# A change to a kernel

A Trainium2 kernel in raw Bass. Each change is traced through the code before it is run; then its result is given, and at the end why.

## The inputs

From the reference program:

~~~python
D_MODEL = 1024
BATCH = 1
SEQ = 512
DEPTH = 1
ATT_HEADS = 8
ATT_KV_HEADS = 2
ATT_HEAD_DIM = 64
ATT_GROUP = ATT_HEADS // ATT_KV_HEADS
ATT_WIDTH = ATT_HEADS * ATT_HEAD_DIM
ATT_KV_WIDTH = ATT_KV_HEADS * ATT_HEAD_DIM
WINDOW = 128
ATT_BLOCK = 128
DN_HEADS = 4
DN_HEAD_DIM = 128
DN_WIDTH = DN_HEADS * DN_HEAD_DIM
CONV_WIDTH = 4
DN_CHUNK = 64
D_MIX = ATT_WIDTH + DN_WIDTH
IN_SPLITS = (ATT_WIDTH, ATT_KV_WIDTH, ATT_KV_WIDTH, 3 * DN_WIDTH, DN_HEADS, DN_HEADS, DN_WIDTH)
D_IN_PROJ = ATT_WIDTH + 2 * ATT_KV_WIDTH + 4 * DN_WIDTH + 2 * DN_HEADS
PEER_HEADS = 8
N_KEYS = 128
N_EXPERTS = N_KEYS * N_KEYS
PEER_QDIM = 128
PEER_HALF = PEER_QDIM // 2
PEER_TOPK = 16
PEER_TOKEN_BLOCK = 128
EPS = 1e-6
kernel_name = "hybrid_swa_sink_gdn_peer_block"
_drawn_inputs = setup_inputs
def setup_inputs(seed: int = 0) -> dict:
    key = jax.random.key(seed)
    ks = jax.random.split(key, 20)
    L = DEPTH
    nrm = jax.random.normal
    dt = jnp.exp(jax.random.uniform(ks[9], (L, DN_HEADS), minval=jnp.log(1e-3), maxval=jnp.log(1e-1)))
    return {
        "x": nrm(ks[0], (BATCH, SEQ, D_MODEL), jnp.float32),
        "norm_mix_g": 1.0 + 0.02 * nrm(ks[1], (L, D_MODEL), jnp.float32),
        "w_in": nrm(ks[2], (L, D_MODEL, D_IN_PROJ), jnp.float32) * D_MODEL ** -0.5,
        "att_q_norm_g": 1.0 + 0.02 * nrm(ks[3], (L, ATT_HEAD_DIM), jnp.float32),
        "att_k_norm_g": 1.0 + 0.02 * nrm(ks[4], (L, ATT_HEAD_DIM), jnp.float32),
        "att_sinks": nrm(ks[5], (L, ATT_HEADS), jnp.float32),
        "att_out_norm_g": 1.0 + 0.02 * nrm(ks[6], (L, ATT_WIDTH), jnp.float32),
        "dn_conv_w": nrm(ks[7], (L, CONV_WIDTH, 3 * DN_WIDTH), jnp.float32) * CONV_WIDTH ** -0.5,
        "dn_a_log": jnp.log(jax.random.uniform(ks[8], (L, DN_HEADS), minval=1.0, maxval=16.0)),
        "dn_dt_bias": dt + jnp.log(-jnp.expm1(-dt)),
        "dn_out_norm_g": 1.0 + 0.02 * nrm(ks[10], (L, DN_HEAD_DIM), jnp.float32),
        "w_out": nrm(ks[11], (L, D_MIX, D_MODEL), jnp.float32) * D_MIX ** -0.5,
        "norm_ffn_g": 1.0 + 0.02 * nrm(ks[12], (L, D_MODEL), jnp.float32),
        "peer_w_q": nrm(ks[13], (L, D_MODEL, PEER_HEADS * PEER_QDIM), jnp.float32) * D_MODEL ** -0.5,
        "peer_sub_keys": nrm(ks[14], (L, PEER_HEADS, 2, N_KEYS, PEER_HALF), jnp.float32) * PEER_HALF ** -0.5,
        "peer_u": nrm(ks[15], (L, N_EXPERTS, D_MODEL), jnp.float32) * D_MODEL ** -0.5,
        "peer_v": nrm(ks[16], (L, N_EXPERTS, D_MODEL), jnp.float32) * D_MODEL ** -0.5,
    }
def setup_inputs(seed=0):
    import zlib
    import numpy as np
    out = dict(_drawn_inputs(seed))
    spreads = {}
    factors = {'att_q_norm_g': 4.441,
     'att_k_norm_g': 5.587,
     'att_sinks': 3.416,
     'att_out_norm_g': 4.938,
     'dn_out_norm_g': 7.314,
     'norm_ffn_g': 8.0,
     'peer_w_q': 4.865,
     'peer_sub_keys': 4.872,
     'peer_u': 5.362,
     'peer_v': 4.868}
    for name, (base, spread) in spreads.items():
        noise = np.random.default_rng([zlib.crc32(name.encode()), seed]).standard_normal(out[name].shape)
        drawn = base * np.exp(spread * noise) if base else spread * noise
        out[name] = jnp.asarray(drawn.astype(out[name].dtype))
    for name, factor in factors.items():
        out[name] = (out[name] * factor).astype(out[name].dtype)
    return out
~~~

## The kernel

This version passes the check below. Parts that the changes do not touch are left out, as marked.

~~~python
from contextlib import ExitStack
import concourse.bass as bass
from concourse import mybir
P = 128
T = 512
TB = T // P
D = 1024
KD = D // P
EPS = 1e-6
HD = 64
NH = 8
NKV = 2
GRP = NH // NKV
ATT = NH * HD
# ... lines 15 to 35 left out
EARLY = 80
NU = 4
TD = T - P
# ... lines 39 to 56 left out
        self.banks, self.done, self.taken = banks, done, taken
# ... lines 58 to 71 left out
    def wait_full(self, eng, name):
        eng.wait_ge(self.done, self.n(name) + 1)
# ... lines 74 to 76 left out
class Tensors:
    pass
class Memory:
    def __init__(self, nc):
        self.nc, self.live = nc, {}
    def take(self, name, shape, dt=F32, at_end=False):
        size = 4
        for n in shape[1:]:
            size *= n
        size = -(-size // 64) * 64
        at = -(-self.nc.sbuf_base // 64) * 64
        gaps = []
        for a, b in sorted(self.live.values()) + [(self.nc.sbuf_usable_end // 64 * 64, 0)]:
            if a - at >= size:
                gaps.append((at, a - size))
            at = max(at, b)
        assert gaps, (name, size, self.live)
        at = gaps[-1][1] if at_end else gaps[0][0]
        self.live[name] = (at, at + size)
        return self.nc.alloc_sbuf_tensor_at(name, shape, dt, offset=at)
    def over(self, name, shape, under, dt=F32, at=0):
        return self.nc.alloc_sbuf_tensor_at(name, shape, dt, offset=self.live[under][0] + at)
    def keep(self, under, size):
        at = self.live[under][0]
        self.live[under + "_kept"] = (at, at + size)
    def drop(self, *names):
        for name in names:
            del self.live[name]
    def local(self, ctx):
        def sb(name, shape, dt=F32):
            t = self.take(name, shape, dt)
            ctx.callback(self.drop, name)
            return t
# ... lines 110 to 147 left out
def input_projection(nc, m, ps, sem, x, norm_mix_g, w_in, conv_w, a_log, dt_bias, q_norm_g, k_norm_g):
# ... lines 149 to 163 left out
    w_hi, w_lo, pads = sem("w_in_hi"), sem("w_in_lo"), sem("conv_pads")
    convd, silud, done = sem("conv_done"), sem("silu_done"), sem("proj_done")
# ... lines 166 to 169 left out
    banks = Banks(ps, done, {"act": sem("proj_by_act"), "dve": sem("proj_by_dve")})
# ... lines 171 to 199 left out
    with ExitStack() as ctx:
        sb = m.mem.local(ctx)
# ... lines 202 to 208 left out
        wh = sb("w_hi", [P, 2, KD, zc], F32R)
        wl = sb("w_lo", [P, 2, KD, zc], F32R)
# ... lines 211 to 226 left out
        with nc.Block() as block:
# ... lines 228 to 372 left out
            def _(dve):
# ... lines 374 to 379 left out
                def x_low(b):
                    for half in range(2):
# ... lines 382 to 384 left out
                        nc.vector.tensor_tensor(xl[v], banks.bank(g)[:].rearrange("p (k t) -> p k t", k=4),
                                                xh[v].bitcast(F32), ALU.subtract).then_inc(banks.taken["dve"], 1)
# ... lines 387 to 476 left out
            def _(pe):
                def three_passes(bank, lh, ll, rh, rl):
# ... lines 479 to 482 left out
                    t.then_inc(done, 1)
# ... lines 484 to 490 left out
                def tok_turn(i):
                    pe.wait_ge(silud, i + 1)
                    for j in range(2):
# ... lines 494 to 498 left out
                        t.then_inc(done, 1)
                pe.wait_ge(made, ident_ready)
                for what, b in first:
                    if what == "xT":
                        pe.wait_ge(normed, b + 1)
                        for half in range(2):
# ... lines 505 to 510 left out
                            t.then_inc(done, 1)
# ... lines 512 to 515 left out
                for n, c in enumerate(order):
# ... lines 517 to 530 left out
                    if n in (8, 9):
                        for i in range(4):
# ... lines 533 to 538 left out
                            t.then_inc(done, 1)
                for b in range(TB):
# ... lines 541 to 545 left out
                    t.then_inc(done, 1)
                    banks.wait_free(pe, ("attk", b))
                    nc.tensor.transpose(banks.bank(("attk", b))[:, 0:P], kn[:, b, :], m.ident[:]).then_inc(done, 1)
                tok_turn(NCONV - 1)
def prepare_mixers(nc, m, ps, sem, sinks, att_out_g, w_att_in, w_out):
    done, vlink, alink = sem("prep_done"), sem("prep_dve"), sem("prep_act")
# ... lines 552 to 560 left out
    banks = Banks(ps[0:5], done, {"act": sem("prep_by_act"), "dve": sem("prep_by_dve")})
# ... lines 562 to 584 left out
    with ExitStack() as ctx:
        sb = m.mem.local(ctx)
# ... lines 587 to 606 left out
        with nc.Block() as block:
            @block.sync
            def _(sp):
# ... lines 610 to 613 left out
                sp.dma_start(m.w_raw[0][:, 0:KD // 2], w[:, 0:KD // 2, 0:T]).then_inc(w_att_in[0], 16)
                sp.wait_ge(pv_done, TB)
                sp.dma_start(m.w_raw[1][:, 0:KD // 2], w[:, 0:KD // 2, T:]).then_inc(w_att_in[1], 16)
            @block.tensor
            def _(pe):
# ... lines 619 to 666 left out
                nc.tensor.matmul(banks.bank("gcol")[:, 16:32], m.chunk_ones[:], gflat,
                                 start=True, stop=True).then_inc(done, 1)
                for b in range(TB):
# ... lines 670 to 673 left out
                    t.then_inc(done, 1)
                def level_0_turn(b):
# ... lines 676 to 680 left out
                    t.then_inc(done, 1)
                for b in range(TB):
                    for g in ("kk", "qkT"):
# ... lines 684 to 688 left out
                        t.then_inc(done, 1)
# ... lines 690 to 693 left out
                for l in LV:
                    for b in range(TB):
# ... lines 696 to 699 left out
                        t.then_inc(done, 1)
# ... lines 701 to 704 left out
                    for b in range(TB):
# ... lines 706 to 708 left out
                        for z, lhs, rhs in (("Z", WT, X), ("ZT", X, WT)):
# ... lines 710 to 713 left out
                            t.then_inc(done, 1)
# ... lines 715 to 718 left out
                for b in range(TB):
                    banks.wait_taken(pe, ("ZT", b, 5))
                    pe.wait_ge(tok_scaled, DN)
                    for q in range(P // CH):
# ... lines 723 to 727 left out
                        t.then_inc(done, 1)
# ... lines 729 to 734 left out
                    t.then_inc(done, 1)
            @block.scalar
            def _(act):
# ... lines 738 to 743 left out
                def pT_copies(b):
                    for i in range(4):
# ... lines 746 to 751 left out
                        nc.scalar.activation(out[:, :, lo:], src[:, :, lo:], ACT.Copy).then_inc(p_out, 1)
# ... lines 753 to 765 left out
                for l in LV:
                    for b in range(TB):
# ... lines 768 to 771 left out
                        nc.scalar.activation(WT[:, b], h4(banks.bank(g)[:]), ACT.Copy).then_inc(banks.taken["act"], 1)
# ... lines 773 to 777 left out
                for b in range(TB):
                    for q in range(P // CH):
                        g = ("wT", b, q)
                        banks.wait_full(act, g)
                        nc.scalar.activation(m.wT[:, b, :, q * CH:(q + 1) * CH],
                                             banks.bank(g)[:, 0:DN * CH].rearrange("p (h c) -> p h c", h=DN),
                                             ACT.Copy).then_inc(banks.taken["act"], 1)
# ... lines 785 to 818 left out
            def _(dve):
# ... lines 820 to 854 left out
                nc.vector.tensor_tensor(gc[:, 1], gc[:, 1], gc[:, 0], ALU.subtract).then_inc(cols, 1)
# ... lines 856 to 866 left out
                def start(b):
                    dve.wait_ge(level_0_in, b + 1)
                    nc.vector.tensor_tensor(X[:, b], idb, lev[:, 0, b], ALU.subtract).then_inc(x0, 1)
# ... lines 870 to 890 left out
                for l in LV:
                    for b in range(TB):
                        banks.wait_full(dve, ("ZT", b, l))
                        if l < 5:
                            nc.vector.tensor_tensor(X[:, b], X[:, b], h4(banks.bank(("Z", b, l))[:]),
                                                    ALU.subtract).then_inc(banks.taken["dve"], 1)
                        nc.vector.tensor_tensor(XT[:, b], XT[:, b], h4(banks.bank(("ZT", b, l))[:]),
                                                ALU.subtract).then_inc(banks.taken["dve"], 1)
# ... lines 899 to 915 left out
def recurrence(nc, m, ps, sem, wa_in, w_out_in, w_q_in, w_out, w_q, dn_out_g, x):
# ... lines 917 to 920 left out
    banks = Banks(ps[4:8], filled, {"dve": sem("fill_by_dve")})
# ... lines 922 to 934 left out
    with ExitStack() as ctx:
        sb = m.mem.local(ctx)
# ... lines 937 to 950 left out
        with nc.Block() as block:
            @block.sync
            def _(sp):
                sp.dma_start(dg[:], dn_out_g[0:1, :].broadcast_to([P, DH])).then_inc(dg_in, 16)
                v = w_out[0].rearrange("(k p) n -> p k n", p=P)
                sp.dma_start(m.acc[:], x[0].rearrange("(b p) d -> p b d", p=P)).then_inc(w_out_in[1], 16)
                for i in range(2):
                    sp.dma_start(m.w_raw[i][:, KA:], v[:, KA:, i * T:(i + 1) * T]).then_inc(w_out_in[i], 16)
                v = w_q[0].rearrange("(k p) n -> p k n", p=P)
                for i in range(2):
                    sp.wait_ge(wa_lo, KA * (i + 1))
                    sp.dma_start(m.w_raw[i][:, 0:KA], v[:, i * KA:(i + 1) * KA, 0:T]).then_inc(w_q_in[0], 16)
# ... lines 963 to 1014 left out
            def _(dve):
# ... lines 1016 to 1027 left out
                def att_low(b):
                    g = ("attT", b)
                    dve.wait_ge(att_hi, b + 1)
                    nc.vector.tensor_tensor(atl[:, :, b * P:(b + 1) * P], k4(banks.bank(g)[:]),
                                            ath[:, :, b * P:(b + 1) * P].bitcast(F32),
                                            ALU.subtract).then_inc(banks.taken["dve"], 1)
                def w_low(i):
                    dve.wait_ge(wa_hi, i + 1)
                    for k in range(KA):
                        nc.vector.tensor_tensor(wal[:, i, k, :], m.w_raw[i][:, k, :], wah[:, i, k, :].bitcast(F32),
                                                ALU.subtract).then_inc(wa_lo, 1)
# ... lines 1039 to 1044 left out
                for c in range(NC):
                    b, q = c // 2, c % 2
                    r = slice(q * CH, (q + 1) * CH)
                    if c:
# ... lines 1049 to 1051 left out
                        nc.vector.tensor_tensor(vnew[r], m.u[r, b], r4(bV[:])[r], ALU.subtract).then_inc(v_new, 1)
# ... lines 1053 to 1071 left out
                    if c == FIRST_C + 1:
                        dve.wait_ge(w_out_in[1], 2 * 16)
# ... lines 1074 to 1088 left out
            def _(act):
                for tb in range(TB):
                    g = ("attT", tb)
                    banks.wait_full(act, g)
                    nc.scalar.activation(ath[:, :, tb * P:(tb + 1) * P], k4(banks.bank(g)[:]),
                                         ACT.Copy).then_inc(att_hi, 1)
                for i in range(2):
                    act.wait_ge(wa_in[i], 16)
                    nc.scalar.activation(wah[:, i], m.w_raw[i][:, 0:KA], ACT.Copy).then_inc(wa_hi, 1)
                for c in range(NC):
# ... lines 1099 to 1101 left out
                    nc.scalar.activation(ot[r, b, :], bO[q][r, :], ACT.Copy).then_inc(o_out, 1)
# ... lines 1103 to 1107 left out
class Selection:
# ... lines 1109 to 1114 left out
        at = [0]
# ... lines 1116 to 1157 left out
        at, before = 0, 0
# ... lines 1159 to 1167 left out
    def part(self, dve, b, part):
# ... lines 1169 to 1213 left out
        elif part == 6:
# ... lines 1215 to 1220 left out
            nc.vector.tensor_tensor(self.best[:], self.best[:], self.bc(self.zsum[:].unsqueeze(2), TOPK),
                                    ALU.subtract).then_inc(self.subbed, 1)
# ... lines 1223 to 1239 left out
        elif part == 9:
# ... lines 1241 to 1246 left out
            link(nc.vector.tensor_tensor(self.column[:], self.flat(self.posf), self.column[:], ALU.subtract))
# ... lines 1248 to 1251 left out
        elif part == 12:
# ... lines 1253 to 1258 left out
            if b:
                t.then_inc(self.pairs_ready, 1)
            else:
# ... lines 1262 to 1268 stand in the diff
    g_in, squares, scale, normed = sem("ffn_gain_in"), sem("h_squares"), sem("h_scale"), sem("h_normed")
    banks = Banks(ps, done, {"act": sem("out_by_act"), "dve": sem("out_by_dve")})
    KO = ATT // P
    TH = T // 2
# ... lines 1273 to 1286 left out
            banks.add(g, ("act", "dve")[g[2] % 2 and not g[1]] if g[0] == "q" else "dve")
    def k4(ap):
        return ap.rearrange("p (k t) -> p k t", k=4)
    def part(t, b, half):
# ... lines 1291 to 1300 stand in the diff
        raw = [m.w_raw[0][:, KO:], m.w_raw[1][:, KO:], m.w_raw[0][:, 0:KO], m.w_raw[1][:, 0:KO]]
        qT = m.mem.over("qT", [P, PH, T], "mixT_split")
        xn = m.mix
        with nc.Block() as block:
            @block.sync
            def _(sp):
                sp.dma_start(gain[:], norm_ffn_g[0:1, :].broadcast_to([P, D])).then_inc(g_in, 16)
                v = w_q[0].rearrange("(k p) n -> p k n", p=P)
                for i in range(2):
                    sp.wait_ge(w_lo, i + 1)
                    sp.dma_start(raw[i], v[:, i * KO:(i + 1) * KO, T:]).then_inc(w_q_in[1], 16)
                for i in range(2):
                    sp.dma_start(m.u_raw[i], u_t[NK - EARLY + i]).then_inc(early_u_in[i], 16)
                sp.wait_ge(normed, TB)
                sp.dma_start(kt[:], keys.rearrange("p (h n) -> p h n", h=PH)).then_inc(k_in, 16)
                banks.wait_taken(sp, ("h", 1, TB - 1))
                sp.dma_start(h_dram, m.acc[:]).then_inc(h_spilled, 16)
                sp.wait_ge(h_spilled, 16)
            @block.tensor
            def _(pe):
                def turn(g, src, at):
# ... lines 1322 to 1326 left out
                    t.then_inc(done, 1)
# ... lines 1328 to 1333 left out
                def hidden(g):
                    half, b = g[1:]
                    pe.wait_ge(w_lo, half + 1)
                    banks.wait_taken(pe, ("mixT", b))
# ... lines 1338 to 1344 stand in the diff
                    banks.wait_taken(pe, ("xT", 2 * th + 1, 1))
                    banks.wait_free(pe, g)
# ... lines 1347 to 1353 stand in the diff
                    t.then_inc(done, 1)
                def key_scores(b):
                    banks.wait_taken(pe, ("q", b // 2, 2))
                    banks.wait_taken(pe, ("q", b // 2, 3))
                    pe.wait_ge(k_in, 16)
                    for hh in range(2):
                        for p in range(2):
                            banks.wait_free(pe, ("s", b, p, hh))
                        for h in range(4):
                            for p in range(2):
# ... lines 1364 to 1367 left out
                                if h == 3:
                                    t.then_inc(done, 1)
                for g in plan:
                    if g[0] == "mixT":
                        turn(g, m.mix, KO)
# ... lines 1373 to 1383 left out
            def _(act):
                def split_w(i):
                    if i < 2:
                        act.wait_ge(w_out_in[i], 16 * (i + 1))
                    else:
# ... lines 1389 to 1395 stand in the diff
                                         accum_out=ss[:, b:b + 1]).then_inc(squares, 1)
                def x_high(b):
                    for half in range(2):
                        banks.wait_full(act, ("xT", b, half))
                        nc.scalar.activation(part(m.xh, b, half), k4(banks.bank(("xT", b, half))[:]),
                                             ACT.Copy).then_inc(x_hi, 1)
                def query_out(th, j):
                    g = ("q", th, j)
                    banks.wait_full(act, g)
                    nc.scalar.activation(qT[:, 2 * j:2 * j + 2, th * TH:(th + 1) * TH],
                                         banks.bank(g)[:].rearrange("p (e t) -> p e t", e=2),
                                         ACT.Copy).then_inc(banks.taken["act"], 1)
                def scores_out(b):
                    for hh in range(2):
                        g = ("s", b, 0, hh)
                        banks.wait_full(act, g)
                        nc.scalar.activation(m.s[:, b, 0, 4 * hh:4 * hh + 4, :],
                                             banks.bank(g)[:].rearrange("p (h n) -> p h n", h=4),
                                             ACT.Copy).then_inc(banks.taken["act"], 1)
                split_w(0)
                for b in range(TB):
                    banks.wait_full(act, ("mixT", b))
                    nc.scalar.activation(mixh[:, :, b * P:(b + 1) * P], k4(banks.bank(("mixT", b))[:]),
                                         ACT.Copy).then_inc(mix_hi, 1)
# ... lines 1420 to 1432 left out
                query_out(0, 0)
                query_out(0, 2)
                scores_out(0)
# ... lines 1436 to 1441 stand in the diff
            def _(pool):
                sel.constants(pool)
                link = chain(pool, plink, [0])
                for b in range(TB):
                    pool.wait_ge(squares, b + 1)
                    link(nc.gpsimd.tensor_scalar(ss[:, b:b + 1], ss[:, b:b + 1], 1.0 / D, EPS, ALU.mult, ALU.add))
                    nc.gpsimd.tensor_tensor(ss[:, b:b + 1], ss[:, b:b + 1], m.neg_half[:, 0:1],
                                            ALU.pow).then_inc(scale, 1)
            @block.vector
# ... lines 1451 to 1457 stand in the diff
                    banks.wait_full(dve, g)
                    v = m.acc[:, b, half * T:(half + 1) * T]
                    nc.vector.tensor_tensor(v, v, banks.bank(g)[:], ALU.add).then_inc(banks.taken["dve"], 1)
                def rows(b):
                    dve.wait_ge(scale, b + 1)
                    nc.vector.scalar_tensor_tensor(xn[:, b, :], m.acc[:, b, :], ss[:, b:b + 1], gain[:],
                                                   ALU.mult, ALU.mult).then_inc(normed, 1)
                def x_low(b):
                    for half in range(2):
                        dve.wait_ge(x_hi, 2 * b + half + 1)
                        nc.vector.tensor_tensor(part(m.xl, b, half), k4(banks.bank(("xT", b, half))[:]),
                                                part(m.xh, b, half).bitcast(F32),
                                                ALU.subtract).then_inc(banks.taken["dve"], 1)
# ... lines 1471 to 1484 left out
                for b in range(TB):
                    dve.wait_ge(mix_hi, b + 1)
                    v = (slice(None), slice(None), slice(b * P, (b + 1) * P))
                    nc.vector.tensor_tensor(mixl[v], k4(banks.bank(("mixT", b))[:]), mixh[v].bitcast(F32),
                                            ALU.subtract).then_inc(banks.taken["dve"], 1)
# ... lines 1490 to 1514 left out
                scores_out(1)
                dve.wait_ge(sel.consts, 1)
                banks.wait_taken(dve, ("s", 0, 0, 1))
# ... lines 1518 to 1523 stand in the diff
    def __init__(self, nc, sem, slots, xn0, sidx, sgate, table, take):
        self.nc, self.slots, self.xn0, self.sidx, self.sgate, self.table = nc, slots, xn0, sidx, sgate, table
        self.landed = [sem(f"pair_rows{i}") for i in range(len(slots))]
# ... lines 1527 to 1531 left out
        self.sums = take("pair_sum", [P, 2, D])
# ... lines 1533 to 1542 left out
    def dot(self, dve, k):
        n = len(self.slots)
        dve.wait_ge(self.landed[k % n], 16 * (k // n + 1))
        row, at = self.slot(k)[:, 0:D], k % (2 * GRP4)
# ... lines 1547 to 1552 left out
        g, at = k // GRP4, k % (2 * GRP4)
# ... lines 1554 to 1572 left out
    places, at, due = [], 0, 0.0
# ... lines 1574 to 1581 left out
            at, due = at + 1, due - 1.0
        places.append(here)
    places[-1] = places[-1] + todo[at:]
    return places
# ... lines 1586 to 1592 stand in the diff
    NBT = P // BT
    RING = 3
    ST = 16
    BATCHES = [(b, k) for b in range(1, TB) for k in range(NBT)]
    NB_ = len(BATCHES)
    LAST = 4
    FIRST = EARLY - NB_ - LAST
    def early(n):
        return FIRST + n
    todo = [(0, part) for part in range(AHEAD, sel.PARTS)] + [(b, part) for b in range(1, TB) for part in range(sel.PARTS)]
    in_first = todo[:sel.PARTS - AHEAD + sel.PARTS]
# ... lines 1604 to 1609 left out
    ready_at = {what[0]: n for n, what in beside.items() if what[1] == sel.PARTS - 1}
# ... lines 1611 to 1628 left out
    with ExitStack() as ctx:
        sb = m.mem.local(ctx)
# ... lines 1631 to 1636 left out
        u_raw = m.u_raw
        uh, ul = m.u_split[:, 0:2, :], m.u_split[:, 2:4, :]
# ... lines 1639 to 1646 left out
        with nc.Block() as block:
            @block.sync
            def _(sp):
                def load_u(n):
                    if n >= NU:
                        sp.wait_ge(u_lo, n - NU + 1)
                    if n < EARLY:
                        sp.dma_start(u_raw[n % NU], u_t[NK - EARLY + n]).then_inc(u_in[n % NU], 16)
                    else:
                        sp.dma_start(u_raw[n % NU], u_t[n - EARLY]).then_inc(next_u[n % NU], 16)
                for n in range(2, FIRST + NU):
                    load_u(n)
                for n, (b, k) in enumerate(BATCHES):
# ... lines 1660 to 1666 left out
                    if n == 2 * NBT:
                        banks.wait_full(sp, ("small", TB - 1))
                        for i in range(len(m.v_raw)):
                            sp.dma_start(m.v_raw[i], v_rows[i]).then_inc(nxt.v_in[i], 16)
                for half in range(2):
                    sp.wait_ge(stored[half], 16 * (TD // ST // 2))
                sp.dma_start(m.gates_0, gates[0]).then_inc(nxt.g_in[0], 16)
                for n in range(EARLY - LAST + NU, EARLY + NU):
# ... lines 1675 to 1684 stand in the diff
                    pairs_of_0.fetch(pool, k)
            @block.tensor
            def _(pe):
                def up(n):
                    g = ("up", n)
                    banks.wait_free(pe, g)
                    pe.wait_ge(u_lo, n + 1)
                    q = n % 2
                    for k in range(KD):
                        w = slice(k * P, (k + 1) * P)
                        nc.tensor.matmul(banks.bank(g)[:, 0:TD], uh[:, q, w], m.xh[:, k, P:], start=(k == 0), stop=False)
                        nc.tensor.matmul(banks.bank(g)[:, 0:TD], uh[:, q, w], m.xl[:, k, P:], start=False, stop=False)
                        t = nc.tensor.matmul(banks.bank(g)[:, 0:TD], ul[:, q, w], m.xh[:, k, P:], start=False,
                                             stop=(k == KD - 1))
                    t.then_inc(done, 1)
                def pairs(b):
                    banks.wait_free(pe, ("small", b))
                    pe.wait_ge(sel.pairs_ready, b)
# ... lines 1703 to 1705 left out
                    t.then_inc(done, 1)
                for n in range(FIRST):
# ... lines 1708 to 1710 left out
                for n, (b, k) in enumerate(BATCHES):
                    up(early(n))
                    pe.wait_ge(oj_ready, n + 1)
                    for i in range(BT // 4):
# ... lines 1715 to 1721 left out
                        t.then_inc(done, 1)
# ... lines 1723 to 1727 left out
            def _(act):
                def split_u(n):
                    if n < EARLY:
                        act.wait_ge(u_in[n % NU], 16 * (n // NU + 1))
                    else:
                        act.wait_ge(next_u[n % NU], 16)
                    if n >= 2:
                        banks.wait_full(act, ("up", n - 2))
                    nc.scalar.activation(uh[:, n % 2, :], u_raw[n % NU], ACT.Copy).then_inc(
                        u_hi if n < EARLY else nxt.u_hi_ready, 1)
                def gelu(n):
                    banks.wait_full(act, ("up", n))
                    if n >= 2:
                        act.wait_ge(nxt.ge_out[n % 2], 16 * (n // 2))
# ... lines 1742 to 1746 left out
                    act.dma_start(gelus[n], ge[:, n % 2, :]).then_inc(nxt.ge_out[n % 2], 16)
                def gated(n):
# ... lines 1749 to 1751 left out
                    for t in range(BT):
                        ins = nc.scalar.activation(og[:, slot(b, k), t, :], oi[:, slot(b, k), t, :], ACT.Copy,
# ... lines 1754 to 1756 left out
                def evict(n):
                    b, k = BATCHES[n]
                    gelu(early(n))
                    for i in range(BT // 4):
# ... lines 1761 to 1764 left out
                        if q >= 2 and at % ST == 0:
                            act.wait_ge(stored[half], 16 * (q // 2))
                        t0 = at % ST
# ... lines 1768 to 1775 stand in the diff
                        sel.exps(act, EXPS[n])
                for n in range(NB_):
                    gated(n)
# ... lines 1779 to 1782 left out
                    for b in sub_at:
                        if n == sub_at[b] + 2:
                            sel.exps(act, b)
# ... lines 1786 to 1790 left out
            def _(dve):
# ... lines 1792 to 1803 left out
                def early_low(n):
                    if n < EARLY:
                        dve.wait_ge(u_hi, n + 1)
                        u_low(nc.vector, n).then_inc(u_lo, 1)
                    else:
                        dve.wait_ge(nxt.u_hi_ready, n - EARLY + 1)
                        u_low(nc.vector, n).then_inc(nxt.u_ready, 1)
                def first_keys(n):
# ... lines 1812 to 1818 stand in the diff
                pairs_out(1)
                for b, part in behind_1:
                    sel.part(dve, b, part)
                dve.wait_ge(u_lo, FIRST)
                early_low(FIRST)
                first_keys(0)
                for n in range(NB_):
# ... lines 1826 to 1829 left out
                    early_low(early(n) + 1)
                    if n in beside:
                        sel.part(dve, *beside[n])
# ... lines 1833 to 1836 left out
                for n in range(EARLY - LAST + 1, EARLY + 1):
                    early_low(n)
def experts(nc, m, ps, sem, u_in, u_t, v_rows, gates, gelus, h_dram, out, pairs_of_0, before, steps, nxt):
    NV, NG2, NA = 4, 4, 4
# ... lines 1841 to 1845 left out
    h_in, g_in, v_in = sem("h_again"), nxt.g_in, nxt.v_in
    ge_in = [sem(f"gelu_in{i}") for i in range(NG2)]
    u_hi_ready, u_ready, v_hi_ready, v_ready = nxt.u_hi_ready, nxt.u_ready, sem("v_hi_ready"), sem("v_ready")
    up_done, gelu_done, gate_f, gate_hi, gated = (sem(n) for n in ("up_done", "gelu_done", "gate_f", "gate_hi", "gated"))
    down_done, rows_out, out_done = (sem(n) for n in ("down_done", "rows_out", "out_stored"))
    bank_up = ps[0:2]
    bank_down = ps[2:8]
    n_before = sum(what == "dot" for place in before for what, _ in place)
    f = lambda ap: ap.bitcast(F32)
    with ExitStack() as ctx:
        sb = m.mem.local(ctx)
# ... lines 1857 to 1863 stand in the diff
        vl_late = m.mem.over("v_lo_late", [P, 2, D], "u_raw_more", F32R)
        def halves(two, late, n):
            q = n % 2 if n < NMT else (2 + n - NMT) % 4
            return two[:, q, :] if q < 2 else late[:, q - 2, :]
# ... lines 1868 to 1870 left out
            return halves(vl2, vl_late, n)
        gt = m.gate_tiles
        af = m.mem.over("act_tile", [P, TD], "early_gelu")
# ... lines 1874 to 1881 stand in the diff
                def load_v(n):
                    if n >= NV:
                        sp.wait_ge(v_ready, n - NV + 1)
# ... lines 1885 to 1889 left out
                def load_u(n):
                    sp.wait_ge(u_ready, n - NU + 1)
                    sp.dma_start(u_raw[n % NU], u_t[n]).then_inc(u_in[n % NU], 16)
                def load_gelu(n):
                    sp.wait_ge(gate_f, n - NG2 + 1)
                    if n == NMT:
                        for i in range(2):
                            sp.wait_ge(nxt.ge_out[i], 16 * (EARLY // 2))
# ... lines 1898 to 1901 left out
                for n in range(NK):
# ... lines 1903 to 1908 left out
                    if n == NMT + 4:
                        sp.wait_ge(up_done, NMT)
                        sp.dma_start(h[:], h_dram).then_inc(h_in, 16)
# ... lines 1912 to 1961 left out
            def _(act):
                def split_u(n):
                    act.wait_ge(u_in[n % NU], 16 * (n // NU + 1))
                    if n >= 2:
                        act.wait_ge(up_done, n - 1)
                    nc.scalar.activation(uh[:, n % 2, :], u_raw[n % NU], ACT.Copy).then_inc(u_hi_ready, 1)
                def split_v(n):
# ... lines 1969 to 1973 left out
                    nc.scalar.activation(vh(n), v_raw[n % NV], ACT.Copy).then_inc(v_hi_ready, 1)
                def split_act(n):
                    act.wait_ge(gate_f, n + 1)
                    if n >= NA:
                        act.wait_ge(down_done, n - NA + 1)
                    nc.scalar.activation(ah[:, n % NA, :], af[:], ACT.Copy).then_inc(gate_hi, 1)
                split_u(1)
                for n in range(NK + 1):
# ... lines 1982 to 1984 left out
                    if n < NMT:
# ... lines 1986 to 1988 left out
                        nc.scalar.activation(ge[n % NG2][:], bank_up[n % 2][:, 0:TD], ACT.Gelu).then_inc(gelu_done, 1)
# ... lines 1990 to 1994 left out
            def _(dve):
                def split_u(n):
                    dve.wait_ge(u_hi_ready, n + 1)
                    nc.vector.tensor_tensor(ul[:, n % 2, :], u_raw[n % NU], f(uh[:, n % 2, :]),
                                            ALU.subtract).then_inc(u_ready, 1)
                def split_v(n):
                    dve.wait_ge(v_hi_ready, n + 1)
                    nc.vector.tensor_tensor(vl(n), v_raw[n % NV], f(vh(n)),
                                            ALU.subtract).then_inc(v_ready, 1)
                def gate(n):
# ... lines 2005 to 2013 left out
                    else:
                        for i in range(2):
                            dve.wait_ge(nxt.ge_out[i], 16 * (EARLY // 2))
                    nc.vector.tensor_tensor(af[:], ge[n % NG2][:], gt[:, it % 2, :, jj], ALU.mult).then_inc(gate_f, 1)
                def split_act(n):
                    dve.wait_ge(gate_hi, n + 1)
                    nc.vector.tensor_tensor(al[:, n % NA, :], af[:], f(ah[:, n % NA, :]), ALU.subtract).then_inc(gated, 1)
# ... lines 2021 to 2043 left out
def hybrid_layer(nc, a, out):
    gates = nc.dram_tensor("gates", [NK // GJ, NK, TD, GJ], F32, kind="Internal").ap()
    gelus = nc.dram_tensor("early_gelus", [EARLY, P, TD], F32, kind="Internal").ap()
    h_dram = nc.dram_tensor("h_spill", [P, TB, D], F32, kind="Internal").ap()
    with ExitStack() as ctx:
        sem = lambda name: ctx.enter_context(nc.semaphore(name))
        ps = [ctx.enter_context(nc.psum_tensor(f"bank{i}", [P, 512], F32)) for i in range(8)]
        mem = Memory(nc)
        m = Tensors()
        m.mem = mem
# ... lines 2054 to 2071 left out
        input_projection(nc, m, ps, sem, a["x"], a["norm_mix_g"], a["w_in"], a["dn_conv_w"], a["dn_a_log"],
                         a["dn_dt_bias"], a["att_q_norm_g"], a["att_k_norm_g"])
        mem.drop("qa", "ab")
# ... lines 2075 to 2078 left out
        m.kdec = mem.take("kdec", [P, DN, T])
        m.egrow = mem.take("egrow", [P, TB, DN, P])
        m.mix = mem.take("mix", [P, TB, D], at_end=True)
        m.s = mem.take("scores", [P, TB, 2, PH, NK], at_end=True)
        m.s_parts = m.s[:].rearrange("p b q h n -> p (b q h n)").rearrange("p (i n) -> p i n", i=4)
        raw = m.s[:].rearrange("p b q h n -> p (b q h n)").rearrange("p (i k n) -> p i k n", i=2, k=KD)
        m.w_raw = [raw[:, 0], raw[:, 1]]
        w_att_in = [sem(f"w_att_in{i}") for i in range(2)]
        prepare_mixers(nc, m, ps, sem, a["att_sinks"], a["att_out_norm_g"], w_att_in, a["w_out"])
        mem.drop("tok", "unitT", "g", "beta", "upper", "lower", "chunk_ones", "blockdiag", "levels")
        mem.drop("kva", "attqT", "attkT", "att_mask")
        w_out_in, w_q_in = [[sem(f"{name}{i}") for i in range(2)] for name in ("w_out_in", "w_q_in")]
        m.acc = mem.take("acc", [P, TB, D])
        recurrence(nc, m, ps, sem, w_att_in, w_out_in, w_q_in, a["w_out"], a["peer_w_q"], a["dn_out_norm_g"], a["x"])
        mem.drop("z", "wT", "u", "qkT", "qdT", "kdec", "egrow")
        m.xh = mem.take("x_hi", [P, KD, T], F32R, at_end=True)
        m.xl = mem.take("x_lo", [P, KD, T], F32R, at_end=True)
# ... lines 2096 to 2107 stand in the diff
        more = mem.take("pair_rows", [P, 2, 2 * D])
        slots = [rows[:, i] for i in range(4)] + [more[:, i] for i in range(2)]
        pairs_of_0 = Gathered(nc, sem, slots, m.mix[:, 0, :], sidx[:], sgate[:], a["peer_uv"], mem.take)
# ... lines 2111 to 2123 stand in the diff
        v_rows = a["peer_v"][0].rearrange("(i j) d -> j i d", j=NK)
        routing(nc, m, ps, sem, early_u_in, u_in, a["peer_u"], v_rows, gates, gelus, pairs_of_0, before, sel, nxt)
        experts(nc, m, ps, sem, u_in, a["peer_u"], v_rows, gates, gelus, h_dram, out, pairs_of_0, before, after, nxt)
def kernel(**inputs):
# ... lines 2128 to 2132 left out
    a["peer_sub_keys"] = a["peer_sub_keys"][0].transpose(1, 3, 0, 2).reshape(P, PH * NK)
    a["peer_uv"] = np.concatenate([a["peer_u"][0], a["peer_v"][0]], axis=1)
    a["peer_u"] = a["peer_u"][0].reshape(NK, NK, KD, P).transpose(1, 3, 2, 0).reshape(NK, P, D)
# ... lines 2136 to 2142 left out
    out = nc.dram_tensor("out_0", (1, T, D), F32, kind="ExternalOutput").ap()
# ... lines 2144 to 2146 left out
~~~

## The check

Each version is built for the chip and then run in the instruction-level simulator with its race detector on. The run must end, and the outputs must be finite and agree with the reference within bounds. A version can fail by a data race, a semaphore race, a deadlock, NaN or inf, wrong values, a read of memory that it has not written, or a refusal by the build. The simulator fills memory that was never written with NaN and refuses most reads of bytes that still belong to an earlier tile.

## Change 1, to the kernel above

~~~diff
--- before.py
+++ after.py
@@ -1262,7 +1262,7 @@
                 link(nc.vector.scalar_tensor_tensor(self.column[:], self.small[:, 0, :], float(NK), self.small[:, 2, :],
                                                     ALU.mult, ALU.add))
                 link(nc.vector.tensor_copy(self.sidx, self.column[:]))
-def output_projection(nc, m, ps, sem, w_out_in, w_q_in, early_u_in, u_t, norm_ffn_g, w_q, keys, h_dram, sel):
+def output_projection(nc, m, ps, sem, w_out_in, w_q_in, early_u_in, u_t, norm_ffn_g, w_q, keys, h_dram, sel, nxt):
     done, plink = sem("out_done"), sem("out_pool")
     w_hi, w_lo, mix_hi = sem("w_oq_hi"), sem("w_oq_lo"), sem("mix_hi")
     h_spilled, k_in, x_hi = sem("h_spilled"), sem("keys_in"), sem("x_hi")
@@ -1291,10 +1291,14 @@
         return t[:, 4 * half:4 * half + 4, b * P:(b + 1) * P]
     with ExitStack() as ctx:
         sb = m.mem.local(ctx)
+        wh = m.mem.take("w_oq_h", [P, 4, KO, T], F32R, at_end=True)
+        m.u_split = m.mem.over("u_split", [P, 4, D], "w_oq_h", F32R)
+        uh, ul = m.u_split[:, 0:2], m.u_split[:, 2:4]
+        def place(i):
+            return (i + 2) % 4
         gain = sb("ffn_gain", [P, D])
         mixs = sb("mixT_split", [P, 2, KO, T], F32R)
         mixh, mixl = mixs[:, 0], mixs[:, 1]
-        wh = sb("w_oq_h", [P, 4, KO, T], F32R)
         wl = sb("w_oq_l", [P, 4, KO, T], F32R)
         ss = sb("h_ss", [P, TB])
         kt = m.mem.over("sub_keys", [P, PH, NK], "ffn_gain")
@@ -1338,7 +1342,7 @@
                     banks.wait_free(pe, g)
                     v = slice(b * P, (b + 1) * P)
                     product(banks.bank(g)[:], range(KO), lambda k: mixh[:, k, v], lambda k: mixl[:, k, v],
-                            lambda k: wh[:, half, k, :], lambda k: wl[:, half, k, :]).then_inc(done, 1)
+                            lambda k: wh[:, place(half), k, :], lambda k: wl[:, place(half), k, :]).then_inc(done, 1)
                 def queries(g):
                     th, j = g[1:]
                     pe.wait_ge(w_lo, 4 if j < 2 else 6)
@@ -1347,7 +1351,7 @@
                     for e in range(2):
                         h = 2 * j + e
                         v, c = slice((h % 4) * P, (h % 4 + 1) * P), slice(th * TH, (th + 1) * TH)
-                        at = 2 if h < 4 else 0
+                        at = 0 if h < 4 else 2
                         t = product(banks.bank(g)[:, e * TH:(e + 1) * TH], range(KD),
                                     lambda k: wh[:, at + k // KO, k % KO, v], lambda k: wl[:, at + k // KO, k % KO, v],
                                     lambda k: m.xh[:, k, c], lambda k: m.xl[:, k, c])
@@ -1389,7 +1393,7 @@
                         act.wait_ge(w_q_in[i // 2 - 1], 2 * 16)
                     if i >= 4:
                         banks.wait_full(act, ("h", 1, TB - 1))
-                    nc.scalar.activation(wh[:, i % 4], raw[i % 4], ACT.Copy).then_inc(w_hi, 1)
+                    nc.scalar.activation(wh[:, place(i)], raw[i % 4], ACT.Copy).then_inc(w_hi, 1)
                 def square(b):
                     banks.wait_taken(act, ("h", 1, b))
                     nc.scalar.activation(xn[:, b, :], m.acc[:, b, :], ACT.Square,
@@ -1436,6 +1440,11 @@
                 scores_out(1)
                 for j in range(4):
                     query_out(1, j)
+                    if j == 2:
+                        for i in range(2):
+                            act.wait_ge(early_u_in[i], 16)
+                            banks.wait_full(act, ("q", 1, 1))
+                            nc.scalar.activation(uh[:, i, :], m.u_raw[i], ACT.Copy).then_inc(nxt.u_hi, 1)
                 scores_out(2)
                 scores_out(3)
             @block.gpsimd
@@ -1451,7 +1460,7 @@
             def _(dve):
                 def split_w(i):
                     dve.wait_ge(w_hi, i + 1)
-                    nc.vector.tensor_tensor(wl[:, i % 4], raw[i % 4], wh[:, i % 4].bitcast(F32),
+                    nc.vector.tensor_tensor(wl[:, place(i)], raw[i % 4], wh[:, place(i)].bitcast(F32),
                                             ALU.subtract).then_inc(w_lo, 1)
                 def add_h(half, b):
                     g = ("h", half, b)
@@ -1518,6 +1527,10 @@
                 banks.wait_taken(dve, ("s", 0, 1, 1))
                 for step in range(AHEAD):
                     sel.part(dve, 0, step)
+                for i in range(2):
+                    dve.wait_ge(nxt.u_hi, i + 1)
+                    nc.vector.tensor_tensor(ul[:, i, :], m.u_raw[i], uh[:, i, :].bitcast(F32),
+                                            ALU.subtract).then_inc(nxt.u_lo, 1)
                 scores_out(2)
                 scores_out(3)
 class Gathered:
@@ -1586,7 +1599,7 @@
 def routing(nc, m, ps, sem, u_in, next_u, u_t, v_rows, gates, gelus, pairs_of_0, steps, sel, nxt):
     done = sem("rt_done")
     oj_ready, oi_ready, og_ready = sem("rt_onehot_j"), sem("rt_onehot_i"), sem("rt_onehot_gated")
-    u_hi, u_lo = sem("early_u_hi"), sem("early_u_lo")
+    u_hi, u_lo = nxt.u_hi, nxt.u_lo
     stored = [sem("gates_out0"), sem("gates_out1")]
     banks = Banks(ps, done, {"act": sem("rt_by_act"), "dve": sem("rt_by_dve")})
     BT = 8
@@ -1675,10 +1688,8 @@
                     load_u(n)
             @block.gpsimd
             def _(pool):
-                for n in range(1, FIRST):
+                for n in range(2, FIRST):
                     pool.wait_ge(u_hi, n + 1)
-                    if n == 1:
-                        pool.wait_ge(u_lo, 1)
                     u_low(nc.gpsimd, n).then_inc(u_lo, 1)
                 pool.wait_ge(sel.scores_read, 1)
                 for k in range(nxt.fetched):
@@ -1768,8 +1779,6 @@
                         nc.scalar.activation(stage[:, half, :, t0:t0 + 4, :].rearrange("p g t j -> p t g j"),
                                              banks.bank(g)[:].rearrange("p (t g j) -> p t g j", t=4, j=GJ),
                                              ACT.Copy).then_inc(banks.taken["act"], 1)
-                split_u(0)
-                split_u(1)
                 for n in range(FIRST):
                     gelu(n)
                     if n in EXPS:
@@ -1812,7 +1821,6 @@
                     if n >= RING:
                         dve.wait_ge(og_ready, BT // 4 * (n - RING + 1))
                     one_hot(oi, n, 0).then_inc(oi_ready, 1)
-                early_low(0)
                 sel.link(dve)(nc.vector.memset(pairs_of_0.sums[:], 0.0))
                 for b, part in in_first:
                     sel.part(dve, b, part)
@@ -1857,7 +1865,9 @@
         u_raw = m.u_raw
         v_raw = m.v_raw
         uh, ul = m.u_split[:, 0:2, :], m.u_split[:, 2:4, :]
-        h = m.mem.over("h_rows", [P, TB, D], "u_split")
+        h = m.mem.over("h_rows", [P, TB, D], "w_oq_h_kept")
+        ah = sb("act_hi", [P, NA, TD], F32R)
+        al = sb("act_lo", [P, NA, TD], F32R)
         vh2 = sb("v_hi", [P, 2, D], F32R)
         vl2 = sb("v_lo", [P, 2, D], F32R)
         vh_late = m.mem.over("v_hi_late", [P, 2, D], "u_raw", F32R)
@@ -1874,8 +1884,6 @@
         ge = [m.mem.over(f"gelu_tile{i}", [P, TD], "mix_kept", F32, 4 * (2 * D + TD * i)) for i in range(2)]
         ge.append(m.mem.over("gelu_tile2", [P, TD], "early_gelu", F32, 4 * TD))
         ge += [sb(f"gelu_tile{i}", [P, TD]) for i in range(3, NG2)]
-        ah = sb("act_hi", [P, NA, TD], F32R)
-        al = sb("act_lo", [P, NA, TD], F32R)
         with nc.Block() as block:
             @block.sync
             def _(sp):
@@ -2096,12 +2104,15 @@
         u_first = mem.take("u_raw", [P, 2, D])
         m.u_raw = [u_first[:, i, :] for i in range(2)]
         early_u_in, u_in = [[sem(f"{name}{i}") for i in range(NU)] for name in ("early_u_in", "u_in")]
+        nxt = Tensors()
+        nxt.u_hi, nxt.u_lo = sem("early_u_hi"), sem("early_u_lo")
         sgate, sidx = mem.take("pair_gate", [P, HA]), mem.take("pair_index", [P, HA], U32)
         sel = Selection(nc, sem, mem, m.s, sgate[:], sidx[:])
         output_projection(nc, m, ps, sem, w_out_in, w_q_in, early_u_in, a["peer_u"], a["norm_ffn_g"], a["peer_w_q"],
-                          a["peer_sub_keys"], h_dram, sel)
+                          a["peer_sub_keys"], h_dram, sel, nxt)
         mem.keep("mix", 4 * D + 4 * HA * TOPK)
-        mem.drop("mix", "acc")
+        mem.keep("w_oq_h", 16 * D)
+        mem.drop("mix", "acc", "w_oq_h")
         u_more = mem.take("u_raw_more", [P, NU - 2, D])
         m.u_raw += [u_more[:, i, :] for i in range(NU - 2)]
         rows = m.s[:].rearrange("p b q h n -> p (b q h n)").rearrange("p (i d) -> p i d", i=4)
@@ -2111,13 +2122,11 @@
         rates = [2.0] * (P // 8) + [3.0] * (NK - EARLY) + [1.0] * EARLY
         steps = pair_steps(rates)
         before, after = steps[:P // 8], steps[P // 8:]
-        m.u_split = mem.take("u_split", [P, 2 * 2, D], F32R)
         m.early_gelu = mem.take("early_gelu", [P, 2, TD])
         m.v_raw = [mem.over(f"v_raw{i}", [P, D], "selection", F32, 4 * D * i)[:] for i in range(3)]
         m.v_raw.append(mem.over("v_raw3", [P, D], "mix_kept", F32, 4 * D)[:])
         onehots = mem.take("onehots", [P, 2, TD, GJ])
         m.gate_tiles, m.gates_0 = onehots, onehots[:, 0]
-        nxt = Tensors()
         nxt.g_in, nxt.v_in = [sem(f"gates_in{i}") for i in range(2)], [sem(f"v_in{i}") for i in range(4)]
         nxt.u_hi_ready, nxt.u_ready, nxt.ge_out = sem("u_hi_ready"), sem("u_ready"), [sem(f"early_gelu_out{i}") for i in range(2)]
         nxt.fetched = sum(what == "add" for place in before for what, _ in place) + len(slots)
~~~

### Trace

1. The hunks, in order.
- `output_projection` gains `nxt`.
- `wh` moves from local `sb` to `take(..., at_end=True)`; `m.u_split` [P, 4, D] lies over it; `uh` = rows 0:2, `ul` = rows 2:4; `place(i) = (i + 2) % 4`.
- `hidden` reads `wh`/`wl` at `place(half)`.
- `queries`: `at` swapped to 0 for h < 4, else 2.
- ScalarE `split_w` writes `wh[:, place(i)]`.
- ScalarE, after `query_out(1, 2)`: two copies into `uh`, incrementing `nxt.u_hi`.
- VectorE `split_w` uses `place(i)`.
- VectorE: two subtractions into `ul`, incrementing `nxt.u_lo`.
- `routing` takes `u_hi`, `u_lo` from `nxt`.
- GpSimd loop starts at n = 2; its wait on `u_lo` goes.
- `split_u(0)`, `split_u(1)`, then `early_low(0)` removed.
- `experts`: `h` over "w_oq_h_kept"; `ah`, `al` allocated earlier (two hunks).
- `hybrid_layer`: `nxt` created earlier; `keep("w_oq_h", 16 * D)`, drop; the old `u_split` take and the later `nxt` removed.

2. Bytes per partition. KO = 512 / 128 = 4. `wh` is 4 × 4 × 512 × 4 = 32768 bytes, 8192 per slot. `u_split` is 4 × 1024 × 4 = 16384 bytes, 4096 per row. So `uh` covers bytes 0 to 8191, slot 0 of `wh`; `ul` covers 8192 to 16383, slot 1. `keep` holds 16 × 1024 = 16384 bytes, exactly `u_split`. `h` [P, 4, 1024] fp32 is 16384 bytes at the same offset, so it fits as before. The total of live memory cannot be formed from the printed lines; no buffer grows.

3. Slots of the weights. place(0..5) = 2, 3, 0, 1, 2, 3. Splits 0, 1 (w_out halves) go to slots 2, 3, and `hidden` reads place(0) = 2, place(1) = 3. Splits 2, 3 (w_q columns 0:T, k 0–3 and 4–7) go to slots 0, 1. For h < 4, `at + k // KO` gives 0 for k = 0, 1 for k = 7: matched. Splits 4, 5 (columns T:) overwrite slots 2, 3 behind `banks.wait_full(act, ("h", 1, TB - 1))`, the last reader of w_out; h ≥ 4 reads 2 and 3. The waits `w_lo` 4 for j < 2 and 6 otherwise still count the right splits. The permutation is consistent on all three engines.

4. Does the `uh` copy overwrite slot 0 while TensorE reads it? Slots 0 and 1 are read by groups ("q", th, 0) and ("q", th, 1), heads 0 to 3. The copy is preceded by `banks.wait_full(act, ("q", 1, 1))`, a wait on `done` at that group's count, incremented by the group's last matmul. The Trainium skill, "TensorE: Matmul & The Clock Gate", states that matmuls start and end in program order, so every group planned before it is finished too. ("q", 1, 0) is waited on by `query_out(1, 0)`, and ScalarE has passed `query_out(0, 0)`. ("q", 0, 1) belongs to VectorE by line 1287 (`g[2] % 2 and not g[1]`); the `plan` order is left out, but `scores_out(0)` on ScalarE waits on key scores of block 0, which wait for ("q", 0, 3) taken. That points to th = 0 being complete; the position of ("q", 0, 1) in the plan is not printed. VectorE's read of `wh[:, 0]` in `split_w(2)` is covered by `w_lo` ≥ 4, which TensorE waited on before ("q", 1, 1). ScalarE's earlier write of slot 0 is covered by the same chain, through `w_hi`.

5. Source of the copy. `act.wait_ge(early_u_in[i], 16)` matches one DMA each, `u_t[NK - EARLY + i]` into `m.u_raw[i]`, the same tiles that `split_u(0)` and `split_u(1)` waited for with 16 × (0 + 1). `routing`'s `load_u` starts at 2 and uses `u_in[2]`, `u_in[3]`, then `u_in[0]` at n = 4, reaching 32 = 16 × (4 // 4 + 1). Counts hold.

6. Does the `ul` write hit slot 1 early? VectorE waits `nxt.u_hi` ≥ i + 1, incremented by a ScalarE copy issued after the wait on ("q", 1, 1). That chain orders the write after TensorE's reads of slot 1, and after the write of `uh[:, i]` that it reads. VectorE's own read of `wh[:, 1]` in `split_w(3)` completed at `w_lo` = 4, earlier on that chain. Operands are SBUF, all from partition 0, in the forms of `split_u` in `experts`: F32R output, F32 view for the read.

7. Can the new VectorE wait close a cycle? VectorE now stops before `scores_out(2)` until ScalarE passes `query_out(1, 2)`. TensorE must fill ("q", 1, 0..2), each behind `wait_free`. With 8 banks in rotation, the previous holder of such a bank was filled earlier in the plan. Score banks of blocks 2 and 3 cannot be earlier: `key_scores(2)` waits ("q", 1, 2) and ("q", 1, 3) taken. Everything else VectorE evacuates ("mixT", ("q", 0, odd), scores 0 and 1, "xT", "h") stands at or before `scores_out(1)`, ahead of the new wait, as far as printed. Conversely `query_out(1, 3)` follows the copies, which need only the DMA and TensorE. The `u_raw` DMA is issued after `w_lo` ≥ 2, early. No cycle appears.

8. Semaphores in `routing`. `u_hi` and `u_lo` both enter at 2. FIRST = 80 − 48 − 4 = 28 with BT = 8 (NBT = 16). GpSimd n = 2 waits `u_hi` ≥ 3, met by `split_u(2)`, which waits ("up", 0) full before rewriting `uh[:, 0]`; so `ul[:, 0]` is also free. `up(0)` and `up(1)` wait `u_lo` ≥ 1, 2, already met. GpSimd adds 26 increments for n = 2..27, total 28, which `dve.wait_ge(u_lo, FIRST)` expects. The removed wait on `u_lo` ordered VectorE's first increment ahead of GpSimd's. Now GpSimd's first increment follows `split_u(2)`, which follows `up(0)`. Is VectorE's second increment ordered before it? It lies in the previous `nc.Block()`; the kernel reuses freed memory across blocks (`acc` dropped, then retaken), which rests on the block boundary separating them. The builder's boundary code is not printed. `load_u(4)` waits `u_lo` ≥ 1 before rewriting `u_raw[0]`: met by the reader itself. Whether the omitted lines call `split_u(n + 2)` fits the removed calls for 0 and 1.

9. Names. `uh` and `ul` are written under `m.u_split` and read under `m.u_split` in `routing` and `experts`. The upper 16384 bytes of `wh` are released after the block; later takes write them first. `nxt` is defined before `output_projection` and keeps its later fields. `h` is loaded behind `up_done` ≥ NMT at an unchanged point; moving `ah`/`al` alters only placement in the gaps, which `take` keeps disjoint.

10. Weighing. No certain fault follows from the printed lines. The riskiest new access is the ScalarE write of `uh` over slot 0 of `wh`, closed by `banks.wait_full(act, ("q", 1, 1))`, with `ul` chained through `dve.wait_ge(nxt.u_hi, i + 1)`. Residual risks: no gap fitting after the new placement, and the unprinted plan order. The forecast is a pass.

Verdict before the run: it passes the check (chance of passing: 77 in 100).

### Result

The version passed the check. It also gave the right result on a Trainium2 chip.

## Why change 1 passed

A near version read memory that it had not written, or went out of bounds:

~~~text
RuntimeError: Attempt to read data for sbuf tensor u_split_4758 (id: 119) accessed memory that's potentially conflicting with
  - first_u_3728 (line 98, 
~~~

From that version to this one:

~~~diff
--- before.py
+++ after.py
@@ -1293,6 +1293,6 @@
         sb = m.mem.local(ctx)
         wh = m.mem.take("w_oq_h", [P, 4, KO, T], F32R, at_end=True)
-        uh = m.mem.over("first_u", [P, 4, D], "w_oq_h", F32R)
-        uh, ul = uh[:, 0:2], uh[:, 2:4]
+        m.u_split = m.mem.over("u_split", [P, 4, D], "w_oq_h", F32R)
+        uh, ul = m.u_split[:, 0:2], m.u_split[:, 2:4]
         def place(i):
             return (i + 2) % 4
@@ -2123,5 +2123,4 @@
         steps = pair_steps(rates)
         before, after = steps[:P // 8], steps[P // 8:]
-        m.u_split = mem.over("u_split", [P, 2 * 2, D], "w_oq_h_kept", F32R)
         m.early_gelu = mem.take("early_gelu", [P, 2, TD])
         m.v_raw = [mem.over(f"v_raw{i}", [P, D], "selection", F32, 4 * D * i)[:] for i in range(3)]
~~~

The change moves the first two `u` splits out of `routing` into `output_projection`, so bytes written in one function are read in another. The deciding rule is the simulator's, seen in the message: most reads of bytes that still belong to an earlier tensor are refused.

The near version wrote the splits under `"first_u"` and later declared a second tensor, `mem.over("u_split", [P, 2 * 2, D], "w_oq_h_kept", F32R)`. `keep` reuses the start offset, so both cover the same 16384 bytes. With `split_u(0)`, `split_u(1)`, `early_low(0)` and GpSimd's n = 1 trip removed, nothing shown writes `u_split` before `up(0)`. The message names `u_split_4758` against `first_u_3728`; the reader is likely a matmul of `up(0)`, though no instruction is named.

The passing version declares `m.u_split = m.mem.over("u_split", [P, 4, D], "w_oq_h", F32R)` once, and writers and readers slice that one tensor. `h_rows` is also a new name over `"w_oq_h_kept"`, but `sp.dma_start(h[:], h_dram)` fills it. The overwrite of weight slots 0 and 1 is held back by `banks.wait_full(act, ("q", 1, 1))` and `dve.wait_ge(nxt.u_hi, i + 1)`.

The near version on a chip: not run; its addresses are the same.

The trace in hindsight. Step 9 decided it: `uh` and `ul` are written and read under `m.u_split`, the point where the near version failed. Step 10 ranked the overwrite of slot 0 as the riskiest access and did not list the name. The counts hold: 32768 and 16384 bytes, FIRST = 80 − 48 − 4 = 28, 2 + 26 = 28 increments. Steps 4 and 7 rested on the left-out `plan` and VectorE order. Step 8 rested on the block boundary and on unprinted `split_u(n + 2)` calls. The result settles the fit in memory and shows no race or deadlock from those orders.

To carry over. When the first write of a buffer moves into an earlier function and the buffer is an overlay on kept memory, check that the later readers use the same tensor object as the writer, not a second declaration at the same offset.
